# A change to a kernel

A Trainium2 kernel in raw Bass. Each change is traced through the code before it is run; then its result is given, and at the end why.

## The inputs

From the reference program:

~~~python
D_MODEL = 1024
BATCH = 1
SEQ = 256
DEPTH = 2
D_MIX = D_MODEL
GROUP_W = D_MIX // 4
MLA_HEADS = 4
MLA_NOPE = 64
MLA_ROPE = 32
MLA_V = GROUP_W // MLA_HEADS
MLA_Q_LORA = 192
MLA_KV_LORA = 128
ML_HEADS = 4
ML_DH = GROUP_W // ML_HEADS
ML_CHUNK = 64
SC_CH = GROUP_W
SC_WIDTH = 3
DF_HEADS = 4
DF_V = GROUP_W // DF_HEADS
DF_DK = DF_V // 2
Q_BLOCK = 128
ROPE_THETA = 10000.0
N_EXPERTS = 16
N_GROUPS = 4
E_PER_GROUP = N_EXPERTS // N_GROUPS
TOPK_GROUPS = 1
TOP_K = 2
D_EXPERT = 256
DN_ALPHA = (2 * DEPTH) ** 0.25
DN_BETA = (8 * DEPTH) ** -0.25
LN_EPS = 1e-5
RMS_EPS = 1e-6
IN_SIZES = (
    MLA_Q_LORA, MLA_KV_LORA, MLA_ROPE,
    GROUP_W, GROUP_W, GROUP_W, ML_HEADS, ML_HEADS, GROUP_W,
    SC_CH, SC_CH, SC_CH,
    2 * DF_HEADS * DF_DK, 2 * DF_HEADS * DF_DK, DF_HEADS * DF_V,
)
IN_COLS = sum(IN_SIZES)
kernel_name = "hybrid_mla_mlstm_conv_diffattn_grouped_moe"
_drawn_inputs = setup_inputs
def setup_inputs(seed: int = 0) -> dict:
    key = jax.random.key(seed)
    ks = iter(jax.random.split(key, 32))
    f32 = jnp.float32
    L = DEPTH
    def nrm(shape, scale):
        return jax.random.normal(next(ks), shape, f32) * scale
    def gain(shape):
        return 1.0 + nrm(shape, 0.02)
    return {
        "x": nrm((BATCH, SEQ, D_MODEL), 1.0),
        "c": nrm((BATCH, D_MODEL), 1.0),
        "w_ada": nrm((L, D_MODEL, 6 * D_MODEL), 0.5 * D_MODEL ** -0.5),
        "b_ada": nrm((L, 6 * D_MODEL), 0.02),
        "w_in": nrm((L, D_MODEL, IN_COLS), D_MODEL ** -0.5),
        "mla_g_q": gain((L, MLA_Q_LORA)),
        "mla_g_kv": gain((L, MLA_KV_LORA)),
        "mla_w_uq": nrm((L, MLA_Q_LORA, MLA_HEADS * (MLA_NOPE + MLA_ROPE)), MLA_Q_LORA ** -0.5),
        "mla_w_ukv": nrm((L, MLA_KV_LORA, MLA_HEADS * (MLA_NOPE + MLA_V)), MLA_KV_LORA ** -0.5),
        "ml_b_i": nrm((L, ML_HEADS), 0.1),
        "ml_b_f": jnp.linspace(3.0, 6.0, ML_HEADS, dtype=f32)[None, :] + nrm((L, ML_HEADS), 0.1),
        "sc_w": nrm((L, SC_WIDTH, SC_CH), SC_WIDTH ** -0.5),
        "df_lq1": nrm((L, DF_DK), 0.1),
        "df_lk1": nrm((L, DF_DK), 0.1),
        "df_lq2": nrm((L, DF_DK), 0.1),
        "df_lk2": nrm((L, DF_DK), 0.1),
        "df_g": gain((L, DF_V)),
        "w_out": nrm((L, D_MIX, D_MODEL), DN_BETA * D_MIX ** -0.5),
        "ln1_g": gain((L, D_MODEL)),
        "ln1_b": nrm((L, D_MODEL), 0.02),
        "w_router": nrm((D_MODEL, N_EXPERTS), D_MODEL ** -0.5),
        "b_router": nrm((N_EXPERTS,), 0.01),
        "w1": nrm((L, N_EXPERTS, D_MODEL, D_EXPERT), D_MODEL ** -0.5),
        "w3": nrm((L, N_EXPERTS, D_MODEL, D_EXPERT), D_MODEL ** -0.5),
        "w2": nrm((L, N_EXPERTS, D_EXPERT, D_MODEL), DN_BETA * D_EXPERT ** -0.5),
        "ln2_g": gain((L, D_MODEL)),
        "ln2_b": nrm((L, D_MODEL), 0.02),
    }
def setup_inputs(seed=0):
    import zlib
    import numpy as np
    out = dict(_drawn_inputs(seed))
    spreads = {}
    factors = {'mla_g_q': 8.0,
     'mla_g_kv': 8.0,
     'mla_w_uq': 2.813,
     'ml_b_i': 3.382,
     'df_lq1': 5.457,
     'df_lk1': 4.554,
     'df_lq2': 8.0,
     'df_lk2': 6.02,
     'df_g': 8.0}
    for name, (base, spread) in spreads.items():
        noise = np.random.default_rng([zlib.crc32(name.encode()), seed]).standard_normal(out[name].shape)
        drawn = base * np.exp(spread * noise) if base else spread * noise
        out[name] = __import__('jax').numpy.asarray(drawn.astype(out[name].dtype))
    for name, factor in factors.items():
        out[name] = (out[name] * factor).astype(out[name].dtype)
    return out
~~~

## The kernel

This version passes the check below. Parts that the changes do not touch are left out, as marked.

~~~python
import math
from collections import namedtuple
from contextlib import ExitStack
import concourse.bass as bass
import numpy as np
from concourse import mybir
F32 = mybir.dt.float32
F32R = mybir.dt.float32r
BF16 = mybir.dt.bfloat16
I32 = mybir.dt.int32
ENG = mybir.EngineType
ALU = mybir.AluOpType
ACT = mybir.ActivationFunctionType
AX = mybir.AxisListType
P = 128
D = 1024
S = 256
NT = S // P
KC = D // P
DEPTH = 2
Q_LORA, KV_LORA, ROPE, NOPE = 192, 128, 32, 64
QK = NOPE + ROPE
NH = 4
# ... lines 24 to 26 left out
N_EXP, N_GRP = 16, 4
MOD_W = 32
F_EXP = 256
# ... lines 30 to 37 left out
W_WIDTH = 264
# ... lines 39 to 41 left out
N_SLOTS = 10
W_RAW = ((0, 1, 2, 3), (6, 7, 3, 8, 9))
W_HIGH = ((7, 8, 9), (2, 0, 1))
W_OUT_HIGH = (4, 5, 6, 7)
W_OUT_PIECES = 4
Y_ORDER = (4, 5, 0, 1, 6, 7, 2, 3)
E_RAW = (4, 5, 6, 7, 3)
E_HIGH = (0, 1, 2)
E_DOWN = (8, 9)
N_CHUNKS = 2 * N_EXP
E_WORDS = KC * F_EXP
ADA_W = 1024
ADA_SLOTS = 3
ADA_OPEN = 9
ADA_COLS = 6 * D
ADA_EARLY = 5
ADA_REUSED = 4
def ada_tiles():
# ... lines 60 to 65 left out
    for l in range(DEPTH):
# ... lines 67 to 70 left out
        if l == 0:
            add("next_late", nxt[ADA_EARLY:])
    where, loads, newest, newest_section = [], [0] * ADA_OPEN, [None] * ADA_OPEN, {}
    start = 0
    for i, (l, k, m, ring) in enumerate(tiles):
# ... lines 76 to 81 left out
        newest[buf], newest_section[l, m] = i, i
        previous = ring
# ... lines 84 to 93 stand in the diff
COUNTS = 64
CAP = P
N_ARENA = 11080
C_GQ, C_GKV, C_DFG, C_L, C_BI, C_BF, C_SC = 0, 192, 320, 384, 512, 513, 514
N_CUR = 520
K_COS, K_SIN, K_PRIO, K_LI = 0, 2 * ROPE, 4 * ROPE, 4 * ROPE + N_EXP
# ... lines 100 to 106 stand in the diff
    return 0.8 - 0.6 * math.exp(-0.3 * l)
def shape_constants():
    inv = (1.0 / (np.float32(10000.0) ** (np.arange(0, ROPE, 2, dtype=np.float32) / np.float32(ROPE)))).astype(np.float32)
    ang = np.arange(S, dtype=np.float32)[:, None] * inv[None, :]
# ... lines 111 to 115 left out
    c[:, K_PRIO:K_PRIO + N_EXP] = np.arange(N_EXP, 0, -1)
    for l in range(DEPTH):
# ... lines 118 to 126 left out
def build(nc, a, out):
    ctx = ExitStack()
    with ctx:
        def sb(name, shape, dt=F32):
            return ctx.enter_context(nc.sbuf_tensor(name, shape, dt))
        def sem(name):
            return ctx.enter_context(nc.semaphore(name))
        bank = [ctx.enter_context(nc.psum_tensor(f"bank{i}", [P, 512], F32)) for i in range(8)]
        slot_bytes, u_bytes = 4 * KC * W_WIDTH, 4 * KC * S
        slots_at = -(-nc.sbuf_base // 32) * 32
        u_at = slots_at + N_SLOTS * slot_bytes
# ... lines 138 to 144 stand in the diff
            return [at(f"{name}{i}", shape, slots_at + i * slot_bytes, dt) for i in range(N_SLOTS)]
        w_ring = in_slots("w_ring", [P, KC, W_WIDTH])
        w_lo = in_slots("w_lo", [P, KC, W_WIDTH], F32R)
        w_hi = in_slots("w_hi", [P, KC, W_WIDTH], F32R)
        e_ring = in_slots("e_ring", [P, E_WORDS])
        e_lo = in_slots("e_lo", [P, E_WORDS], F32R)
        e_hi = in_slots("e_hi", [P, E_WORDS], F32R)
        uT = at("uT", [P, KC, S], u_at)
        u_hi = at("u_hi", [P, KC, S], u_at, F32R)
        to_slot_r = at("to_slot_r", [P, NT, N_GRP * CAP], u_at, F32R)
        from_slot = at("from_slot", [P, NT, N_GRP * CAP], u_at + 4 * NT * N_GRP * CAP, F32R)
        gate_row = at("gate_row", [P, 2, D], gate_at)
        u_lo = at("u_lo", [P, KC, S], gate_at, F32R)
# ... lines 158 to 162 left out
        yg_at = us_at + 4 * KC * N_GRP * CAP
        yg_hi = at("yg_hi", [P, D], yg_at, F32R)
        yg_lo = at("yg_lo", [P, D], yg_at + 4 * D, F32R)
        xn_hi = at("xn_hi", [P, NT, D], yg_at, F32R)
# ... lines 167 to 172 stand in the diff
        ada_ring = [sb(f"ada_ring{i}", [P, ADA_W]) for i in range(ADA_SLOTS)]
# ... lines 174 to 180 stand in the diff
        const = sb("const", [P, N_CONST])
        ident_mask = sb("ident_mask", [P, 2 * P])
        im_bf = sb("im_bf", [P, 4 * P], BF16)
        head_r = sb("head_r", [NH, NH], F32R)
        rows_hi, rows_lo = sb("rows_hi", [NH, 384], F32R), sb("rows_lo", [NH, 384], F32R)
        w_rt = sb("w_rt", [P, KC, N_EXP])
        b_rt = sb("b_rt", [P, N_EXP])
        c_col = sb("c_col", [P, KC])
        mcol = sb("mcol", [P, 2, 2, KC])
        st = sb("st", [P, NT, 2, 6])
        mv = sb("mv", [P, NT, 2])
# ... lines 192 to 195 left out
        def attention_buffer(*dims):
            lo = arena_used[0]
# ... lines 198 to 208 left out
        zG = sb("zG", [P, NT, 8])
        sig_o = attention_buffer(NT, GW)
        m_v = attention_buffer(NT, GW)
        mqT = attention_buffer(2, S)
        mkT = attention_buffer(2, S)
        conv_at = arena_used[0]
        conv = attention_buffer(1540)
        cbT = attention_buffer(2, S)
        kvn = attention_buffer(NT, NH * 2 * DV)
        qf = attention_buffer(NT, NH * QK)
        kf = attention_buffer(NT, NH * QK)
# ... lines 220 to 226 stand in the diff
        den = sb("den", [P, NT, NH])
        rden = sb("rden", [P, NT, NH])
        lam = sb("lam", [P, 8])
        score = sb("score", [P, NT, N_EXP])
        gates = sb("gates", [P, NT, N_EXP])
        rt = sb("rt", [P, 264])
        group_bf = sb("group_bf", [P, NT, N_GRP], BF16)
        before_bf = sb("before_bf", [P, P], BF16)
        ones_bf = sb("ones_bf", [P, P], BF16)
        path = sb("path", [1, 1], I32)
# ... lines 237 to 268 left out
        acc_bias_rest = sem("acc_bias_rest")
        slot_in = [sem(f"slot_loaded{i}") for i in range(N_SLOTS)]
# ... lines 271 to 276 stand in the diff
        ln_in = sem("ln_in")
        entry_var, entry_rstd, entry_ready = sem("entry_var"), sem("entry_rstd"), sem("entry_ready")
# ... lines 279 to 320 left out
        rows_g = sem("rows_g")
        rows_g_out = sem("rows_g_out")
        row2_done, row2_out, cols2_in = sem("row2_done"), sem("row2_out"), sem("cols2_in")
# ... lines 324 to 352 left out
        moe_sems = [MoeSems(*[sem(f"{name}_{n}") for name in MOE_SEMS]) for n in range(DEPTH)]
# ... lines 354 to 368 left out
        def layer_view(l):
            def nth(of, n):
                return of, l * per_layer[of.name] + n
            return nth
# ... lines 373 to 376 left out
        arrivals, in_slot = {}, [0] * N_SLOTS
# ... lines 378 to 391 left out
        def _(sp):
# ... lines 393 to 396 left out
            def load_ada(i):
                l, k, m, buf, _, before, _ = ADA[i]
                if before is not None:
                    sp.wait_ge(ada_free, before + 1)
                if l > 0 and buf >= ADA_SLOTS:
                    sp.wait_ge(*layer_view(l - 1)(chunk_done, N_CHUNKS))
                sp.dma_start(ada_open[buf][:], ada[l, k, :, m * ADA_W:(m + 1) * ADA_W]).then_inc(ada_in_sem[buf], 16)
            def load_w(l, n):
                Y = layer_view(l)
                if l > 0 and n < len(W_RAW[l]):
                    slot, before = w_slot(l, n), layer_view(l - 1)
                    if slot in E_RAW:
                        sp.wait_ge(*before(chunk_done, max(c for c in range(N_CHUNKS) if E_RAW[c % len(E_RAW)] == slot) + 1))
                    else:
                        sp.wait_ge(*(before(down_done, N_EXP - 1) if slot == E_DOWN[0] else before(moe_done, 2 * NT)))
# ... lines 412 to 429 left out
            sp.dma_start(b_rt[:], a["b_router"].unsqueeze(0).to_broadcast([P, N_EXP])).then_inc(const_in, 16)
            def load_up(l, c):
                Y = layer_view(l)
                slot, e, h = E_RAW[c % len(E_RAW)], c // 2, c % 2
# ... lines 434 to 436 left out
                for q, name in enumerate(("w1", "w3")):
                    sp.dma_start(dst[:, q, :, :], a[name].rearrange("l e (p k) f -> l e p k f", k=KC)[
                        l, e, :, h * KC // 2:(h + 1) * KC // 2, :]).then_inc(slot_in[slot], 16)
            def load_down(l, e):
                if e >= 2:
                    sp.wait_ge(*layer_view(l)(down_done, e - 1))
                slot = E_DOWN[e % 2]
                sp.dma_start(e_ring[slot][:].rearrange("p (c n) -> p c n", c=2),
                             a["w2"].rearrange("l e (c p) n -> l e p c n", p=P)[l, e]).then_inc(slot_in[slot], 16)
            for l in range(DEPTH):
                Y = layer_view(l)
                if l > 0:
                    load_w(l, 0)
                for n in range(1, W_TILES):
                    load_w(l, n)
                    if n in ADA_BETWEEN:
                        for q in ADA_BETWEEN[n]:
                            load_ada(ADA_AT["rest", l] + q)
                sp.wait_ge(ada_free, ADA_AT["rest", l] + ADA_REST)
# ... lines 456 to 464 stand in the diff
                for e in range(N_EXP):
                    for c in (2 * e + 5, 2 * e + 6):
                        if c < N_CHUNKS:
                            load_up(l, c)
                    for i in ada_beside(l, e):
                        load_ada(i)
                    if 2 <= e + 1 < N_EXP:
# ... lines 472 to 474 left out
        def _(pool):
            nc.gpsimd.memset(mod_acc[:, 0:2 * D], 0.0).then_inc(acc_zero, 1)
            nc.gpsimd.memset(mod_acc[:, 2 * D:], 0.0).then_inc(acc_zero, 1)
# ... lines 478 to 491 left out
            for l in range(DEPTH):
                Y, M = layer_view(l), moe_sems[l]
                root(1, slice(0, 4))
                if l < DEPTH - 1:
                    pool.wait_ge(*Y(mcol_ready, 1))
                    nc.gpsimd.memset(mod_acc[:, 0:2 * D], 0.0).then_inc(acc_zero, 1)
                def out_low(s):
                    pool.wait_ge(*Y(out_hi_ready, (s + 1) * W_OUT_PIECES))
                    nc.gpsimd.tensor_tensor(w_lo[s][:, :, 0:256], w_ring[s][:, :, 0:256],
                                            w_hi[W_OUT_HIGH[s]][:].bitcast(F32)[:, :, 0:256], ALU.subtract).then_inc(out_lo_ready, 1)
# ... lines 502 to 507 left out
                if l < DEPTH - 1:
                    pool.wait_ge(*Y(row2_done, 4))
                    pool.wait_ge(*Y(rows_g, 6))
                    pool.wait_ge(*Y(chunk_done, N_CHUNKS - 2))
                    nc.gpsimd.memset(mod_acc[:, 2 * D:], 0.0).then_inc(acc_zero, 1)
# ... lines 513 to 517 left out
        def _(act):
            act.wait_ge(acc_zero, 1)
            act.dma_start(mod_acc[0:1, 0:2 * D], a["b_ada"][0:1, 0:2 * D]).then_inc(acc_bias, 16)
# ... lines 521 to 523 left out
            act.dma_start(mod_acc[0:1, 2 * D:], a["b_ada"][0:1, 2 * D:]).then_inc(acc_bias_rest, 16)
            def high_part(l, n):
                Y = layer_view(l)
                act.wait_ge(*arrivals["w", l, n])
                slot = w_high(l, n)
                if n >= W_HI:
                    act.wait_ge(*Y(z_done, 2 * (n - W_HI) + 2))
                elif l > 0:
                    last = max(c for c in range(N_CHUNKS) if E_HIGH[c % len(E_HIGH)] == slot)
                    act.wait_ge(*layer_view(l - 1)(chunk_done, last + 1))
                width = W_IN_TILES[n][1]
                nc.scalar.activation(w_hi[slot][:, :, 0:width], w_ring[w_slot(l, n)][:, :, 0:width],
                                     ACT.Copy).then_inc(hi_ready, 1)
            def up_high(l, c):
                Y = layer_view(l)
                act.wait_ge(*arrivals["up", l, c])
                slot = E_HIGH[c % len(E_HIGH)]
                if c < len(E_HIGH):
                    act.wait_ge(*Y(mix_done, W_OUT_TILES + 1 + slot))
# ... lines 543 to 548 stand in the diff
                        act.wait_ge(*Y(xt_done, (cols * NT + t) * KC + 4 * (k // 4) + 4))
                        act.wait_ge(*(Y(mcol_ready, 1) if cols == 0 else Y(cols2_in, 32)))
# ... lines 551 to 556 left out
            for l in range(DEPTH):
                Y, M = layer_view(l), moe_sems[l]
# ... lines 559 to 562 left out
                if l > 0:
                    act.wait_ge(acc_zero, 2 * l + 2)
                    act.dma_start(mod_acc[0:1, 2 * D:], a["b_ada"][l:l + 1, 2 * D:]).then_inc(acc_bias_rest, 16)
# ... lines 566 to 583 left out
                def ln_load(row, name):
                    act.dma_start(ln_gb[:, row, :], a[name][l:l + 1, :].to_broadcast([P, D])).then_inc(ln_in, 16)
# ... lines 586 to 592 left out
                def latents_out():
                    act.wait_ge(*Y(lat_t, 1))
                    nc.scalar.activation(pT0, bank[0][:, :], ACT.Copy).then_inc(lat_act, 1)
                def log_gates():
                    act.wait_ge(*Y(f_ready, 1))
                    nc.scalar.activation(rows[:, 1, :], rows[:, 1, :], ACT.Exp).then_inc(ac, 1)
                    act.wait_ge(*Y(ac, 1))
                    nc.scalar.activation(rows[:, 1, :], rows[:, 1, :], ACT.Ln, bias=1.0).then_inc(lf_ready, 1)
# ... lines 601 to 605 left out
                def d_out_all():
                    for t in range(NT):
                        act.wait_ge(*Y(d_t, t + 1))
                        nc.scalar.activation(dT[:, :, t * P:(t + 1) * P],
                                             bank[t][:, :].rearrange("p (b s) -> p b s", b=4), ACT.Copy).then_inc(d_out, 1)
# ... lines 611 to 618 left out
                def turned_queries_out():
                    for t in range(NT):
                        act.wait_ge(*Y(qk_t, t + 1))
                        nc.scalar.activation(qfT[:, :, t * P:(t + 1) * P],
                                             bank[4 + t][0:QK, :].rearrange("p (h s) -> p h s", h=NH), ACT.Copy).then_inc(qT_out, 1)
                for n, (_, width, kind) in enumerate(W_IN_TILES):
                    for half in range(2):
# ... lines 626 to 634 left out
                        else:
                            dst, scale = dest[kind](half)
                            nc.scalar.activation(dst, src[:, 0:width], ACT.Copy, scale=scale).then_inc(z_out, 1)
# ... lines 638 to 647 left out
                if l < DEPTH - 1:
                    act.wait_ge(acc_zero, 2 * l + 3)
                    act.dma_start(mod_acc[0:1, 0:2 * D], a["b_ada"][l + 1:l + 2, 0:2 * D]).then_inc(acc_bias, 16)
                def out_high(piece):
                    s, part = divmod(piece, W_OUT_PIECES)
                    if part == 0:
                        act.wait_ge(*arrivals["w", l, NW_IN + s])
                    ks = slice(part * KC // W_OUT_PIECES, (part + 1) * KC // W_OUT_PIECES)
                    nc.scalar.activation(w_hi[W_OUT_HIGH[s]][:, ks, 0:256], w_ring[s][:, ks, 0:256],
                                         ACT.Copy).then_inc(out_hi_ready, 1)
                act.wait_ge(*Y(acc_rest, 1))
                for at, m in enumerate(MAP_AT):
                    if at == 12:
                        act.wait_ge(*Y(conv_ready, 1))
                        nc.scalar.activation(u_hi[:, 4:6, :], cbT[:], ACT.Copy).then_inc(y_out_act, 1)
                    if at == 2:
                        for half in range(2):
                            act.wait_ge(*Y(rows_g, half + 1))
                            nc.scalar.activation(gate_row[:, 0, half * 512:(half + 1) * 512], bank[6 + half][:, :],
                                                 ACT.Copy).then_inc(rows_g_out, 1)
# ... lines 668 to 689 left out
                def row2_evict(q):
                    act.wait_ge(*Y(row2_done, q + 1))
# ... lines 692 to 701 left out
                for n, (b, c0) in enumerate(((4, 0), (5, 6), (6, 2))):
# ... lines 703 to 705 left out
                    nc.scalar.activation(u_hi[:, c0:c0 + 2, :], bank[b][:, :].rearrange("p (c s) -> p c s", c=2),
                                         ACT.Copy).then_inc(y_out_act, 1)
                ln_load(0, "ln1_g")
                ln_load(1, "ln1_b")
                def norm_high(t):
# ... lines 711 to 713 left out
                    nc.scalar.activation(xn_hi[:, t, :], xn[:, t, :], ACT.Copy).then_inc(xn_hi_ready, 1)
# ... lines 715 to 722 left out
                ln_load(1, "ln2_b")
                act.wait_ge(*Y(logits, NT))
# ... lines 725 to 730 stand in the diff
                                         scale=mcol[:, 1, 1, k:k + 1]).then_inc(us_hi_out, 1)
                act.wait_ge(*Y(path_ready, 1))
                crowded = nc.values_load(path[0:1, 0:1], engines=[ENG.Activation], min_val=0, max_val=1)
                def silu_out(step, b):
                    if step:
                        act.wait_ge(M.h_ready, step)
# ... lines 737 to 743 stand in the diff
                        act.wait_ge(*Y(rows_g, q + 3))
                        nc.scalar.activation(gate_row[:, 1, q * 256:(q + 1) * 256], bank[5][:, 256:512],
                                             ACT.Copy).then_inc(rows_g_out, 1)
                with act.If(crowded < 1):
                    def group_out(g):
                        act.wait_ge(*Y(down_done, 4 * g + 4))
                        for half in range(2):
                            nc.scalar.activation(yg_hi[:, half * 512:(half + 1) * 512], bank[6 + half][:, :],
                                                 ACT.Copy).then_inc(M.yg_hi, 1)
                    for e in range(N_EXP):
# ... lines 754 to 756 left out
                        if e == 0:
                            act.wait_ge(M.turned_back, 1)
                            nc.scalar.activation(from_slot[:, 0, :], bank[6][:, :], ACT.Copy).then_inc(M.from_act, 1)
                        if 2 * e + 3 < N_CHUNKS:
                            up_high(l, 2 * e + 3)
                        if e % 4 == 0 and e > 0:
                            group_out(e // 4 - 1)
# ... lines 764 to 769 stand in the diff
                        act.wait_ge(M.up_first, e + 1)
                        silu_out(2 * e, 4)
# ... lines 772 to 775 left out
                        if 2 * e + 3 < N_CHUNKS:
                            up_high(l, 2 * e + 3)
# ... lines 778 to 783 stand in the diff
                        act.dma_start(out[0, t * P:(t + 1) * P, :], x_sb[:, t, :]).then_inc(out_done, 16)
            act.wait_ge(out_done, 16 * NT)
        @block.vector
        def _(dve):
# ... lines 788 to 793 left out
            def ada_step(i):
                l, k, m, buf, nth, _, before = ADA[i]
                dve.wait_ge(ada_in_sem[buf], 16 * nth)
                if before is not None:
                    dve.wait_ge(ada_free, before + 1)
                part = mod_acc[:, m * ADA_W:(m + 1) * ADA_W]
                V.scalar_tensor_tensor(out=part, in0=ada_open[buf][:], scalar=c_col[:, k:k + 1], in1=part,
                                       op0=ALU.mult, op1=ALU.add).then_inc(ada_free, 1)
# ... lines 802 to 829 left out
            def rotate(src, dst, heads, dst_heads=None):
                n = NT * heads * ROPE
                h = ROPE // 2
                def table(c0, lo, hi):
                    return const[:, c0:c0 + NT * ROPE].rearrange("p (t r) -> p t r", t=NT)[:, :, lo:hi].unsqueeze(2).to_broadcast(
                        [P, NT, heads, hi - lo])
# ... lines 836 to 841 left out
                    r1 = r1.to_broadcast([P, NT, dst_heads, ROPE])
                    r2 = r2.to_broadcast([P, NT, dst_heads, ROPE])
# ... lines 844 to 852 stand in the diff
                    link(V.scalar_tensor_tensor(out=x_sb[:, t, part], in0=x_sb[:, t, part], scalar=ALPHA,
                                                in1=xn[:, t, part], op0=ALU.mult, op1=ALU.add))
# ... lines 855 to 857 left out
                link(V.scalar_tensor_tensor(out=xn[:, t, :], in0=x_sb[:, t, :], scalar=mv[:, t, 0:1], in1=ln_gb[:, 0, :],
                                            op0=ALU.subtract, op1=ALU.mult))
# ... lines 860 to 862 left out
            def entry_variance(t, done):
                for half in range(2):
                    V.bn_stats(st[:, t, half, :], x_sb[:, t, half * 512:(half + 1) * 512]).then_inc(entry_chain, 1)
                dve.wait_ge(entry_chain, done + 2)
                V.bn_aggr(mv[:, t, :], st[:, t, :, :].rearrange("p a b -> p (a b)")).then_inc(entry_chain, 1)
                dve.wait_ge(entry_chain, done + 3)
# ... lines 869 to 874 left out
            def w_low(l, n):
                dve.wait_ge(*layer_view(l)(hi_ready, n + 1))
                cols = (slice(None), slice(None), slice(0, W_IN_TILES[n][1]))
                V.tensor_tensor(w_lo[w_slot(l, n)][cols], w_ring[w_slot(l, n)][cols],
                                w_hi[w_high(l, n)][:].bitcast(F32)[cols], ALU.subtract).then_inc(lo_ready, 1)
            def up_low(l, c):
                dve.wait_ge(*layer_view(l)(e_hi_ready, c + 1))
# ... lines 882 to 887 stand in the diff
                    dve.wait_ge(c_ready, 1)
                    dve.wait_ge(acc_bias, 16)
                    for n in range(ADA_FIRST):
                        ada_step(n)
# ... lines 892 to 897 left out
                def low_part(t):
                    cols = (slice(None), slice(None), slice(t * P, (t + 1) * P))
                    V.tensor_tensor(u_lo[cols], u_raw[cols], u_hi[:].bitcast(F32)[cols], ALU.subtract).then_inc(u_split, 1)
# ... lines 901 to 957 left out
                V.tensor_copy(pT1, bank[1][0:Q_LORA - P, 0:S]).then_inc(lat_dve, 1)
# ... lines 959 to 961 left out
                V.tensor_tensor(rows[:, 1, :], rows[:, 0, :], rows[:, 1, :], ALU.min).then_inc(f_ready, 1)
# ... lines 963 to 1097 left out
                for p in range(NPAIR + 1):
# ... lines 1099 to 1109 left out
                    if p == 5:
                        diff_out(1)
                        dve.wait_ge(*Y(out_hi_ready, W_OUT_TILES * W_OUT_PIECES))
                        V.tensor_tensor(w_lo[3][:, :, 0:256], w_ring[3][:, :, 0:256],
                                        w_hi[W_OUT_HIGH[3]][:].bitcast(F32)[:, :, 0:256], ALU.subtract).then_inc(out_lo_last, 1)
                    if p == 6:
                        diff_squares()
                        dve.wait_ge(*Y(y_out_act, 1))
                        V.tensor_tensor(y_lo[:, 0:2, :], cbT[:], u_hi[:].bitcast(F32)[:, 4:6, :],
                                        ALU.subtract).then_inc(y_lo_ready, 1)
# ... lines 1120 to 1125 left out
                for n, c0 in enumerate((0, 6, 2)):
                    dve.wait_ge(*Y(y_out_act, n + 2))
                    V.tensor_tensor(y_lo[:, 2 * n + 2:2 * n + 4, :], bank[4 + n][:, :].rearrange("p (c s) -> p c s", c=2),
# ... lines 1129 to 1136 stand in the diff
                    if e == KC - 1:
                        dve.drain().then_inc(acc_last, 1)
                def norm_low(t):
                    dve.wait_ge(*Y(xn_hi_ready, t + 1))
                    dve.wait_ge(*Y(xt_done, (NT + t + 1) * KC))
                    V.tensor_tensor(xn_lo[:, t, :], xn[:, t, :], xn_hi[:, t, :].bitcast(F32), ALU.subtract).then_inc(xn_lo_ready, 1)
# ... lines 1143 to 1169 left out
                over, fits = rt[:, 251:252], rt[:, 252:253]
# ... lines 1171 to 1204 left out
                def choose_experts():
# ... lines 1206 to 1218 left out
                    V.tensor_tensor(gates[:], te(ws), pair_rows(wsum, N_EXP), ALU.mult).then_inc(gates_ready, 1)
                for k in range(KC + 1):
                    if k < KC:
                        dve.wait_ge(*Y(us_hi_out, k + 1))
                        V.scalar_tensor_tensor(out=us_rest[:, k, :], in0=bank[k][:, :], scalar=mcol[:, 1, 1, k:k + 1],
                                               in1=us_hi[:, k, :].bitcast(F32), op0=ALU.mult,
                                               op1=ALU.subtract).then_inc(us_diff, 1)
# ... lines 1226 to 1233 left out
                def hidden(step, gate, b):
                    dve.wait_ge(M.silu_done, step + 1)
                    if step:
# ... lines 1237 to 1242 stand in the diff
                            dve.wait_ge(M.yg_hi, 2 * g + half + 1)
                            part = slice(half * 512, (half + 1) * 512)
                            V.tensor_tensor(yg_lo[:, part], bank[6 + half][:, :], yg_hi[:, part].bitcast(F32),
                                            ALU.subtract).then_inc(M.yg_lo, 1)
                    dve.wait_ge(M.slot_gates, 1)
                    link(V.tensor_copy(gates_s, bank[5][:, F_EXP:F_EXP + N_EXP]))
                    for e in range(N_EXP):
                        hidden(e, gates_s[:, e:e + 1], 0 if e == 0 else 4)
                        if e == 0:
                            dve.wait_ge(M.turned_back, 2)
                            V.tensor_copy(from_slot[:, 1, :], bank[7][:, :]).then_inc(M.from_dve, 1)
                        if 2 * e + 3 < N_CHUNKS:
# ... lines 1255 to 1262 stand in the diff
                    nc.vector.sem_inc(v, 1)
                    dve.wait_ge(*Y(gates_ready, 1))
# ... lines 1265 to 1274 stand in the diff
                for t in range(NT):
                    post_norm(t, 1, lambda t, half: dve.wait_ge(*Y(moe_done, 2 * t + half + 1)), 7 + t,
                              lambda: dve.wait_ge(ln_in, 64 * l + 64)).then_inc(x_done, 1)
                    if l < DEPTH - 1:
# ... lines 1279 to 1285 left out
        def _(pe):
# ... lines 1287 to 1309 left out
            def w_step(l, n, half):
# ... lines 1311 to 1313 left out
                hi, lo = w_hi[w_high(l, n)], w_lo[w_slot(l, n)]
# ... lines 1315 to 1322 left out
                for k in range(KC):
                    for q, (u, wt) in enumerate(((u_hi, hi), (u_hi, lo), (u_lo, hi))):
                        first, final = k == 0 and q == 0, k == KC - 1 and q == 2
# ... lines 1326 to 1392 left out
            def gate_rows():
                pe.wait_ge(*Y(acc_rest, 1))
                pe.wait_ge(*Y(z_out, 24))
                for half in range(2):
                    c0 = 2 * D + half * 512
                    pe.matmul(bank[6 + half][:, :], ones, mod_acc[:, c0:c0 + 512], start=True,
                              stop=True).then_inc(rows_g, 1)
            def gate_rows_2(e, fits):
                q = e - KC - 2
                if 0 <= q < 4:
                    if q == 0:
                        pe.wait_ge(*Y(acc_last, 1))
                    pe.wait_ge(M.ht_out, e if fits else 2 * e + 1)
                    c0 = 5 * D + q * 256
                    pe.matmul(bank[5][:, 256:512], ones, mod_acc[:, c0:c0 + 256], start=True, stop=True).then_inc(rows_g, 1)
            def row_2(q):
                if q == 0:
                    pe.wait_ge(*Y(p_dve, 3))
                elif q == 2:
                    pe.wait_ge(*Y(p_dve, NH))
                c0 = 3 * D + q * 512
                pe.matmul(bank[q][:, :], ones, mod_acc[:, c0:c0 + 512], start=True, stop=True).then_inc(row2_done, 1)
            def causal(dst):
                then_free(pe.matmul(dst[:, 0:384], ident_bf, mask3_bf, start=True, stop=False))
            def scores(p):
# ... lines 1418 to 1425 left out
                if p < 6:
# ... lines 1427 to 1438 left out
                    for i in range(2):
                        pe.matmul(dst[i][:, P:384], q[i][:, P:S], k[i], start=False, stop=True).then_inc(s_done, 1)
                else:
# ... lines 1442 to 1454 left out
                    for i in range(2):
                        pe.matmul(bank[2 * i + 1][:, P:384], q[i][:, P:S], k[i], start=True, stop=True).then_inc(s_done, 1)
# ... lines 1457 to 1465 left out
            def values(at):
# ... lines 1467 to 1492 left out
                pe.matmul(dst[1], pT[:, S:384], v_[1], start=False, stop=True).then_inc(pv_done, 1)
# ... lines 1494 to 1503 left out
            def w_out_step(l, t, s):
                hi, lo = w_hi[W_OUT_HIGH[s]], w_lo[s]
# ... lines 1506 to 1565 left out
            def expert_up(l, e, tile, b, step, first, done):
                if step > 1:
                    pe.wait_ge(M.h_ready, step)
# ... lines 1569 to 1576 left out
                if step == 0:
                    pe.wait_ge(*Y(us_diff, b + 1))
                    for h in range(2):
                        hi, lo = chunk(h)
# ... lines 1581 to 1588 left out
                    for h in range(2):
                        hi, lo = chunk(h)
# ... lines 1591 to 1595 left out
                else:
                    for h in range(2):
                        hi, lo = chunk(h)
# ... lines 1599 to 1606 left out
                        for k in ks:
                            mm = product(us_hi, lo, k, stop=(k == KC - 1))
                        if done:
                            mm.then_inc(chunk_done, 1)
                if not done:
                    mm.then_inc(M.up_first, 1)
            def turn_hidden(step):
                pe.wait_ge(M.h_ready, step + 1)
                for c in range(2):
                    mm = pe.transpose(bank[5][:, c * P:(c + 1) * P], hid[:, c * P:(c + 1) * P], ident)
                mm.then_inc(M.h_turned, 1)
# ... lines 1618 to 1628 stand in the diff
                    mm.then_inc(down_done, 1)
            def turn_back():
                for t in range(NT):
                    for g in range(N_GRP):
                        mm = pe.transpose(bank[6 + t][:, g * CAP:(g + 1) * CAP], to_slot_r[:, t, g * CAP:(g + 1) * CAP].bitcast(F32), ident)
                    mm.then_inc(M.turned_back, 1)
            def gates_to_slots():
                pe.wait_ge(*Y(gates_ready, 1))
                for g in range(N_GRP):
                    for t in range(NT):
                        mm = pe.matmul(bank[5][:, F_EXP + 4 * g:F_EXP + 4 * (g + 1)], to_slot_r[:, t, g * CAP:(g + 1) * CAP].bitcast(F32),
                                       gates[:, t, 4 * g:4 * (g + 1)], start=(t == 0), stop=(t == NT - 1))
                mm.then_inc(M.slot_gates, 1)
            def scatter(g):
                if g == 0:
                    pe.wait_ge(M.from_act, 1)
                    pe.wait_ge(M.from_dve, 1)
                for t in range(NT):
                    for half in range(2):
                        if t == 0:
                            pe.wait_ge(M.yg_hi, 2 * g + half + 1)
                            pe.wait_ge(M.yg_lo, 2 * g + half + 1)
# ... lines 1651 to 1656 left out
            for l in range(DEPTH):
                Y, M = layer_view(l), moe_sems[l]
# ... lines 1659 to 1768 left out
~~~

## The check

Each version is built for the chip and then run in the instruction-level simulator with its race detector on. The run must end, and the outputs must be finite and agree with the reference within bounds. A version can fail by a data race, a semaphore race, a deadlock, NaN or inf, wrong values, a read of memory that it has not written, or a refusal by the build. The simulator fills memory that was never written with NaN and refuses most reads of bytes that still belong to an earlier tile. The race detector takes semaphore waits and drains, with what follows from them, as order. Queue order serves between TensorE's matmuls and transposes, except in the row-tile case below; on another engine it does not order a compute instruction's write after an earlier compute instruction's read, whatever the distance. It also counts as data races, when nothing orders them, two engines on one PSUM bank and 32-partition quadrant, reads included; two matmuls from different row tiles of one tiling mode into one bank and quadrant; and two Pool instructions in which different Q7 cores both read or both write the same 16 partitions, the cores being counted from each operand's start partition. A wait on an engine's compute instruction covers its earlier compute instructions. Most reads of SBUF or PSUM bytes last written under another tensor's name are refused, padding included.

## Change 1, to the kernel above

~~~diff
--- before.py
+++ after.py
@@ -84,10 +84,14 @@
     return where, begin
 ADA, ADA_AT = ada_tiles()
 ADA_FIRST, ADA_REST = 2 * KC, 3 * KC
+def ada_early(l):
+    first = ADA_AT["next"] if l < DEPTH - 1 else ADA_AT["last", l]
+    return range(first, first + ADA_EARLY)
 def ada_beside(l, e):
     late = ADA_FIRST - ADA_EARLY if l < DEPTH - 1 else 0
+    done = 0 if l < DEPTH - 1 else ADA_EARLY
     double = max(0, late - (N_EXP - KC))
-    lo = e + max(0, e - (N_EXP - double))
+    lo = done + e + max(0, e - (N_EXP - double))
     hi = lo + (2 if e >= N_EXP - double else 1)
     return range(ADA_AT["last", l] + lo, ADA_AT["last", l] + min(hi, KC + late))
 ADA_BETWEEN = {n: range(2 * (n - 1), 2 * n if n < NW_IN - 1 else ADA_REST) for n in range(1, NW_IN)}
@@ -100,7 +104,7 @@
 K_IOTA = K_LI + 2 * DEPTH
 K_PLAIN = K_IOTA + P
 N_CONST = K_PLAIN + NT * N_GRP
-MOE_SEMS = ("up_first silu_done h_ready h_turned ht_out yg_hi yg_lo turned_back from_act from_dve "
+MOE_SEMS = ("up_first silu_done h_ready h_turned ht_out ht_lo yg_hi yg_lo turned_back from_act from_dve "
             "slot_gates").split()
 MoeSems = namedtuple("MoeSems", MOE_SEMS)
 def lambda_init(l):
@@ -138,7 +142,8 @@
         gate_at = u_at + u_bytes
         arena_at = gate_at + u_bytes
         tmp_at = arena_at + 4 * N_ARENA
-        sb("stretch", [P, (tmp_at + 8 * D - nc.sbuf_base + 31) // 4 + 1])
+        mod_at = tmp_at + 8 * D
+        sb("stretch", [P, (mod_at + 4 * ADA_COLS - nc.sbuf_base + 31) // 4 + 1])
         def at(name, shape, offset, dt=F32):
             return nc.alloc_sbuf_tensor_at(name, shape, dt, offset=offset)
         def in_slots(name, shape, dt=F32):
@@ -167,6 +172,7 @@
         silu = at("silu", [P, F_EXP], yg_at + 8 * D)
         hid = at("hid", [P, F_EXP], yg_at + 8 * D + 4 * F_EXP)
         hT = at("hT", [P, F_EXP], yg_at + 8 * D + 8 * F_EXP)
+        hT_hi = at("hT_hi", [P, F_EXP], yg_at + 8 * D + 8 * F_EXP, F32R)
         assert yg_at + 8 * D + 12 * F_EXP <= tmp_at
         tmp = at("tmp", [P, 2 * D], tmp_at)
         xn_lo = at("xn_lo", [P, NT, D], tmp_at, F32R)
@@ -174,7 +180,9 @@
         ada_open = ada_ring + [at(f"ada_open{i}", [P, ADA_W], slots_at + 4 * slot_bytes + 4 * ADA_W * i)
                                for i in range(ADA_OPEN - ADA_SLOTS)]
         assert 4 * ADA_W * (ADA_OPEN - ADA_SLOTS) <= 3 * slot_bytes
-        mod_acc = sb("mod_acc", [P, ADA_COLS])
+        mod_acc = at("mod_acc", [P, ADA_COLS], mod_at)
+        down_hi = [at(f"down_hi{i}", [P, 2, D], mod_at + 8 * D * i, F32R) for i in range(2)]
+        down_lo = {slot: at(f"down_lo{slot}", [P, 2, D], slots_at + slot * slot_bytes, F32R) for slot in E_DOWN}
         x_sb = sb("x_sb", [P, NT, D])
         ln_gb = sb("ln_gb", [P, 2, D])
         cur = sb("cur", [P, N_CUR])
@@ -220,7 +228,10 @@
         y_lo = at("y_lo", [P, KC, S], arena_at + 4 * arena_used[0] + 16, F32R)
         dT = attention_buffer(4, S)
         prob = attention_buffer(3, 384)
-        rows = sb("rows", [NH, 4, S])
+        rows_at = -(-nc.sbuf_base // 32) * 32
+        rows_room = sb("rows_room", [P, 4 * S + 8])
+        rows = at("rows", [NH, 4, S], rows_at)
+        hT_lo = at("hT_lo", [P, F_EXP], rows_at, F32R)
         nr_em = sb("nr_em", [P, 2, NT, NH])
         nmax = sb("nmax", [P, 12, NT])
         ssum = sb("ssum", [P, 12, NT])
@@ -271,6 +282,7 @@
         w_free = sem("w_free")
         e_hi_ready, e_lo_ready = sem("e_hi_ready"), sem("e_lo_ready")
         chunk_done, down_done = sem("chunk_done"), sem("down_done")
+        down_hi_ready, down_lo_ready = sem("down_hi_ready"), sem("down_lo_ready")
         ada_in_sem = [sem(f"ada_loaded{i}") for i in range(ADA_OPEN)]
         ada_free = sem("ada_free")
         small_in = sem("small_in")
@@ -456,9 +468,8 @@
                 sp.wait_ge(*Y(w_free, NW_IN))
                 for e in range(2):
                     load_down(l, e)
-                if l < DEPTH - 1:
-                    for i in range(ADA_EARLY):
-                        load_ada(ADA_AT["next"] + i)
+                for i in ada_early(l):
+                    load_ada(i)
                 sp.wait_ge(*Y(mix_done, 2 * W_OUT_TILES))
                 for c in range(len(E_RAW)):
                     load_up(l, c)
@@ -543,6 +554,12 @@
                 else:
                     act.wait_ge(*Y(chunk_done, c - len(E_HIGH) + 1))
                 nc.scalar.activation(e_hi[slot][:], e_ring[E_RAW[c % len(E_RAW)]][:], ACT.Copy).then_inc(e_hi_ready, 1)
+            def down_high(l, e):
+                act.wait_ge(*arrivals["down", l, e])
+                if e >= 2:
+                    act.wait_ge(*layer_view(l)(down_done, e - 1))
+                nc.scalar.activation(down_hi[e % 2][:], e_ring[E_DOWN[e % 2]][:, 0:2 * D].rearrange("p (c n) -> p c n", c=2),
+                                     ACT.Copy).then_inc(down_hi_ready, 1)
             def evict_x(first_bank, cols, *tiles):
                 for t in tiles:
                     for k in range(KC if t == 0 and cols == 1 else KC // 2):
@@ -725,6 +742,11 @@
                 nc.scalar.activation(score[:], bank[0][:, 0:NT * N_EXP].rearrange("p (t e) -> p t e", t=NT),
                                      ACT.Sigmoid).then_inc(score_ready, 1)
                 up_high(l, 2)
+                split_down = l == DEPTH - 1
+                if split_down:
+                    act.wait_ge(*Y(row2_done, 4))
+                    act.wait_ge(*Y(rows_g, 2))
+                    down_high(l, 0)
                 for k in range(KC):
                     act.wait_ge(*Y(sorted_done, k + 1))
                     nc.scalar.activation(us_hi[:, k, :], bank[k][:, :], ACT.Identity, bias=mcol[:, 1, 0, k:k + 1],
@@ -737,7 +759,9 @@
                     nc.scalar.activation(silu[:], bank[b][:, 0:F_EXP], ACT.Silu).then_inc(M.silu_done, 1)
                 def turned_out(step):
                     act.wait_ge(M.h_turned, step + 1)
-                    nc.scalar.activation(hT[:], bank[5][:, 0:F_EXP], ACT.Copy).then_inc(M.ht_out, 1)
+                    if split_down and step:
+                        act.wait_ge(M.ht_lo, step)
+                    nc.scalar.activation((hT_hi if split_down else hT)[:], bank[5][:, 0:F_EXP], ACT.Copy).then_inc(M.ht_out, 1)
                 def gate_out(e):
                     q = e - KC - 2
                     if 0 <= q < 4:
@@ -764,6 +788,8 @@
                         turned_out(e)
                         if 2 * e + 4 < N_CHUNKS:
                             up_high(l, 2 * e + 4)
+                        if split_down and e + 1 < N_EXP:
+                            down_high(l, e + 1)
                     group_out(N_GRP - 1)
                 with act.If(crowded > 0):
                     for e in range(N_EXP):
@@ -778,6 +804,8 @@
                         turned_out(2 * e + 1)
                         if 2 * e + 4 < N_CHUNKS:
                             up_high(l, 2 * e + 4)
+                        if split_down and e + 1 < N_EXP:
+                            down_high(l, e + 1)
                 if l > DEPTH - 2:
                     for t in range(NT):
                         act.wait_ge(*Y(x_done, t + 1))
@@ -844,9 +872,9 @@
                 return V.tensor_tensor(dst, r1, r2, ALU.add)
             def post_norm(t, gate, half_done, nth, ln_wait):
                 for half in range(2):
-                    if t == 0 and half == 1 and gate == 0 and l < DEPTH - 1:
-                        for i in range(ADA_SLOTS, ADA_EARLY):
-                            ada_step(ADA_AT["next"] + i)
+                    if t == 0 and half == 1 and gate == 0:
+                        for i in ada_early(l)[ADA_SLOTS:]:
+                            ada_step(i)
                     half_done(t, half)
                     part = slice(half * 512, (half + 1) * 512)
                     link(V.tensor_tensor(xn[:, t, part], bank[2 * t + half][:, :], gate_row[:, gate, part], ALU.mult))
@@ -882,6 +910,11 @@
                 slot = E_RAW[c % len(E_RAW)]
                 V.tensor_tensor(e_lo[slot][:], e_ring[slot][:], e_hi[E_HIGH[c % len(E_HIGH)]][:].bitcast(F32),
                                 ALU.subtract).then_inc(e_lo_ready, 1)
+            def down_low(e):
+                dve.wait_ge(down_hi_ready, e + 1)
+                slot = E_DOWN[e % 2]
+                V.tensor_tensor(down_lo[slot][:], e_ring[slot][:, 0:2 * D].rearrange("p (c n) -> p c n", c=2),
+                                down_hi[e % 2][:].bitcast(F32), ALU.subtract).then_inc(down_lo_ready, 1)
             for l in range(DEPTH):
                 Y, M = layer_view(l), moe_sems[l]
                 if l < 1:
@@ -1129,8 +1162,8 @@
                                     u_hi[:].bitcast(F32)[:, c0:c0 + 2, :], ALU.subtract).then_inc(y_lo_ready, 1)
                 if l < DEPTH - 1:
                     dve.wait_ge(acc_bias, 16 * (l + 2))
-                    for i in range(ADA_SLOTS):
-                        ada_step(ADA_AT["next"] + i)
+                for i in ada_early(l)[:ADA_SLOTS]:
+                    ada_step(i)
                 def ada_steps(e):
                     for i in ada_beside(l, e):
                         ada_step(i)
@@ -1237,6 +1270,13 @@
                         dve.wait_ge(M.h_turned, step)
                     V.scalar_tensor_tensor(out=hid[:], in0=silu[:], scalar=gate, in1=bank[b][:, F_EXP:2 * F_EXP],
                                            op0=ALU.mult, op1=ALU.mult).then_inc(M.h_ready, 1)
+                split_down = l == DEPTH - 1
+                if split_down:
+                    down_low(0)
+                def hidden_low(step):
+                    if split_down:
+                        dve.wait_ge(M.ht_out, step + 1)
+                        V.tensor_tensor(hT_lo[:], bank[5][:, 0:F_EXP], hT_hi[:].bitcast(F32), ALU.subtract).then_inc(M.ht_lo, 1)
                 with dve.If(crowded < 1):
                     def group_out(g):
                         for half in range(2):
@@ -1255,8 +1295,11 @@
                             up_low(l, 2 * e + 3)
                         if e % 4 == 0 and e > 0:
                             group_out(e // 4 - 1)
+                        hidden_low(e)
                         if 2 * e + 4 < N_CHUNKS:
                             up_low(l, 2 * e + 4)
+                        if split_down and e + 1 < N_EXP:
+                            down_low(e + 1)
                         ada_steps(e)
                     group_out(N_GRP - 1)
                 with dve.If(crowded > 0):
@@ -1265,10 +1308,13 @@
                     for e in range(N_EXP):
                         for t in range(NT):
                             hidden(2 * e + t, gates[:, t, e:e + 1], 4)
+                            hidden_low(2 * e + t)
                         if 2 * e + 3 < N_CHUNKS:
                             up_low(l, 2 * e + 3)
                         if 2 * e + 4 < N_CHUNKS:
                             up_low(l, 2 * e + 4)
+                        if split_down and e + 1 < N_EXP:
+                            down_low(e + 1)
                         ada_steps(e)
                 if l < DEPTH - 1:
                     dve.drain().then_inc(acc_first, 1)
@@ -1618,11 +1664,21 @@
             def expert_down(l, e, step, banks, start, stop, signal):
                 pe.wait_ge(*arrivals["down", l, e])
                 pe.wait_ge(M.ht_out, step + 1)
-                w = e_ring[E_DOWN[e % 2]][:].rearrange("p (c n) -> p c n", c=2)
+                split_down = l == DEPTH - 1
+                if split_down:
+                    pe.wait_ge(down_hi_ready, e + 1)
+                    passes = ((hT_hi, down_hi[e % 2]), (hT_lo, down_hi[e % 2]), (hT_hi, down_lo[E_DOWN[e % 2]]))
+                else:
+                    passes = ((hT, e_ring[E_DOWN[e % 2]][:].rearrange("p (c n) -> p c n", c=2)),)
                 for half in range(2):
-                    for c in range(2):
-                        mm = pe.matmul(bank[banks[half]][:, :], hT[:, c * P:(c + 1) * P], w[:, c, half * 512:(half + 1) * 512],
-                                       start=(start and c == 0), stop=(stop and c == 1))
+                    for q, (h, w) in enumerate(passes):
+                        if half == 0 and q == 1:
+                            pe.wait_ge(M.ht_lo, step + 1)
+                        elif half == 0 and q == 2:
+                            pe.wait_ge(down_lo_ready, e + 1)
+                        for c in range(2):
+                            mm = pe.matmul(bank[banks[half]][:, :], h[:, c * P:(c + 1) * P], w[:, c, half * 512:(half + 1) * 512],
+                                           start=(start and c == 0 and q == 0), stop=(stop and c == 1 and q == len(passes) - 1))
                     if signal == moe_done:
                         mm.then_inc(moe_done, 1)
                 if signal == down_done:
~~~

### Trace

1. Diff, in order.
   - `ada_early`/`ada_beside`: five steps of the last layer's final ADA section move forward.
   - `MOE_SEMS`: gains `ht_lo`.
   - `mod_acc`: moves into the stretch at `mod_at`. `down_hi[0..1]` overlay it; `down_lo` overlays slots 8 and 9.
   - `hT_hi` overlays `hT`; `hT_lo` overlays `rows`.
   - New semaphores `down_hi_ready` and `down_lo_ready`.
   - SP loads `ada_early(l)` in both layers.
   - ACT: `down_high`, and `turned_out` writes `hT_hi`.
   - DVE: early ADA steps, `down_low`, and `hidden_low` (reads bank 5).
   - PE: `expert_down` runs three passes in layer 1.

2. ADA ranges. In layer 1, `late`=0, `double`=0 and `done`=5.
   - e=0 gives tile 5, e=2 gives tile 7, and e=3 gives range(8, 8), which is empty. Tiles 0 to 4 are early: three after the y_lo work, two in `post_norm`. All 8 run once, in list order.
   - Layer 0 keeps `done`=0, and `ada_early(0)` starts at "next" as before.
   - Each step after the first of its section accumulates behind `dve.wait_ge(ada_free, before + 1)`.
   - SP's fourth early load needs a ring buffer freed by the first early step, which DVE runs before `post_norm`, so no cycle forms.
   - `acc_last` still fires at e=7, after tile 7 at e=2. This closes.

3. `down_hi` over `mod_acc`. D=1024, so `down_hi[0]` is bytes 0..8191 (columns 0..2D) and `down_hi[1]` is columns 2D..4D.
   - Late readers: `gate_rows` reads 2D..3D, `row_2` reads 3D..5D, `gate_rows_2` reads 5D..6D.
   - Before `down_high(l, 0)`, ACT waits `row2_done` 4 and `rows_g` 2, which cover the first two readers and earlier PE work. The 5D..6D range lies outside the overlay and is still written and read under `mod_acc`.
   - Pool's printed later memsets sit under `l < DEPTH - 1`. This closes.

4. `down_lo` and the raw slot. `e_ring[slot][:, 0:2D]` is the whole 2048-word tile.
   - DVE writes `down_lo` in place after `down_hi_ready` e+1, so ACT's read of the raw tile is done.
   - SP's reload for e>=2 waits `down_done` e-1. That follows `expert_down(e-2)`, which itself waited `down_lo_ready` e-1.
   - `down_high` for e>=2 waits the same count before overwriting `down_hi[e%2]`. At e=2 it is `down_done` 1; at e=15 it is 14. The two counters are raw totals, but only layer 1 increments them. No stale pass is possible.

5. `rows` and `hT_lo`. `rows_room` holds 4128 bytes, and `rows` takes 4096 from a 32-byte boundary. `hT_lo` uses 1024 bytes per partition there, and DVE writes all 128 partitions before PE reads them. The `rows` readers belong to layer 1's attention, far behind the chain through `mix_done`. SBUF growth is a few tens of bytes.

6. `hT_hi` reuse. Could ACT overwrite it while DVE or PE still reads step-1? The wait `M.ht_lo, step` covers DVE. For PE, the passing code protected `hT` by `h_turned` step+1 alone, so `expert_down(step-1)` must precede `turn_hidden(step)` on PE. TensorE matmuls complete in program order, as the Trainium skill states in its TensorE page. The same edge covers `hT_lo`: DVE writes after `ht_out` step+1, which follows that `h_turned`.

7. Progress, fits branch.
   - At e=0: `hidden(0)`, turn, `turned_out(0)`, `hidden_low(0)`; ACT `up_high(4)` and `down_high(1)`; DVE `up_low(4)` and `down_low(1)`.
   - At e=4: ACT `group_out(0)` needs `down_done` 4. That needs `ht_lo` 4 and `down_lo_ready` 4, both issued by DVE before e=4.
   - At e=14: `down_high(15)` waits `down_done` 14, from `expert_down(13)`. At e=15 no further split is issued.
   - No cycle appears. In `expert_down`, the three passes carry start only at q=0, c=0 and stop at q=2, c=1.

8. Operand checks. `hidden_low` has one PSUM input, one SBUF input and an fp32r SBUF output. All three matmul pairs are fp32r on both sides. The down DVE subtraction has both inputs at partition 0. These are legal.

9. Bank 5. `hidden_low(step)` adds a DVE read of `bank[5][:, 0:F_EXP]` after `ht_out` step+1. Which accesses used `ht_out` as the end of bank 5's reading?
   - `turn_hidden(step+1)` waits `h_ready` step+2. DVE issues `hidden(step+1)` after `hidden_low(step)`, and a wait covers earlier instructions, so this one is ordered.
   - `gate_rows_2` writes `bank[5][:, 256:512]` for e=10..13, behind `pe.wait_ge(M.ht_out, e if fits else 2 * e + 1)`.
   - At e=10 in the fits branch it waits `ht_out` 10, which is ACT's eviction of step 9. That same value is exactly what releases `hidden_low(9)`: `dve.wait_ge(M.ht_out, step + 1)` with step=9. PE's write and DVE's read therefore start from one event, in one bank and all four quadrants. Different columns do not help: the Trainium skill's PSUM page says engines collide by bank and quadrant.

10. Does another edge order step 9's read before that write? `h_ready` 10 precedes `hidden_low(9)`, so it does not. `ht_lo` 10 would, and PE waits for it only inside `expert_down(9)`. The PE loop that places `gate_rows_2(10)` relative to `expert_down(9)` is left out. If `expert_down(9)` came first, it would already have waited `ht_out` 10 and the explicit wait would be redundant. The explicit wait therefore fits a placement before `expert_down(9)`, where nothing covers DVE.

11. The same gap reaches ACT: `gate_out(10)` reads bank 5 after `rows_g` 3, which `gate_rows_2` signals. Without `ht_lo` ahead of it, that ACT read is also unordered with `hidden_low(9)`. Layer 0 has no `hidden_low`, so the exposure begins in layer 1 at e=10.

12. Weighing. The overlays, counts and progress close. The remaining fault is the bank 5 pair at e=10..13, whose printed guard predates the second reader. It hinges on an unshown PE order, and the redundant-wait argument favours the unsafe one. The forecast is a data race on PSUM bank 5 between the `gate_rows_2` matmul and the `hidden_low` read. If `expert_down` comes first in the hidden loop, its `ht_lo` wait closes the pair and the version passes.

Verdict before the run: it fails with a data race (chance of passing: 45 in 100).

### Result

The version failed with a data race.

~~~text
PsumBankConflict: PSUM bank conflict (core 0): PE WRITE(bank5) and the earlier DVE READ(bank5) both use PSUM bank 5, partitions 0-31, and nothing orders them: the earlier instruction is DVE instruction #795 and engine PE is only synchronized with DVE instructions through #794.
Prior Instruction I-4347 : DVE TensorTensor wait:S[ht_out_1]>=10 out=[dt.float32r@hT_lo_141_set:[[256, 128], [1, 256]]] in=[dt.float32@bank5_set:[[512, 128], [1, 256]], dt.float32@hT_hi_125_set:[[256, 128], [1, 256]]] op=AluOpType.subtract  update:S[ht_lo_1]++1
Current Instruction I-9759 :  PE Matmult wait:S[ht_out_1]>=10 out=[dt.float32@bank5_set+256:[[512, 128], [1, 256]]] in=[dt.float32@mod_acc_134_set+5120:[[6144, 128], [1, 256]], dt.float32@ident_mask_set+128:[[256, 128], [1, 128]]] start_tensor_calc=True stop_tensor_calc=True tile_size=(128, 128) tile_position=(0, 0)  update:S[rows_g]++1
~~~

## Trying a fix

Steps 9 and 10 found this: `gate_rows_2` at `e` 10 writes bank5 behind `ht_out_1` >= 10, the count that also releases DVE #795 in `hidden_low(9)`; PE is ordered only through DVE #794. PE must additionally wait for the matching `ht_lo` count in the split layer.

~~~diff
--- before.py
+++ after.py
@@ -1450,4 +1450,6 @@
                         pe.wait_ge(*Y(acc_last, 1))
                     pe.wait_ge(M.ht_out, e if fits else 2 * e + 1)
+                    if l == DEPTH - 1:
+                        pe.wait_ge(M.ht_lo, e if fits else 2 * e + 1)
                     c0 = 5 * D + q * 256
                     pe.matmul(bank[5][:, 256:512], ones, mod_acc[:, c0:c0 + 256], start=True, stop=True).then_inc(rows_g, 1)
~~~

The subtraction that raises `ht_lo` to the awaited count is the last DVE read of bank 5 before the row matmul. `rows_g` carries that order to `gate_out`, and the next subtraction waits for a later `turned_out`. DVE needs only `ht_out` for it, already awaited at the same count, so no new cycle is expected in either branch. The unprinted PE order and the crowded branch, where `hidden_low` precedes `up_low`, remain the main risks. Chance of passing: 85 in 100.

The patched version passed the check.

The run confirms that the added `ht_lo` wait removes the conflict in the branch the simulator took; the patched version was not run on a chip. It cures the fault. At `e` 10 to 13 of the fits branch PE now holds the row matmul, and the matmuls queued behind it, until the previous `hidden_low` is done. Layer 0 keeps its old guard, which suffices there. The message's count of 10 belongs to the fits branch, so the crowded count, `2 * e + 1`, is supported by the printed code alone.

## Why change 1 failed

The rule is the check's own: two engines on one PSUM bank and 32-partition quadrant race unless something orders them, reads included, whatever the columns. Before the change, ACT's eviction in `turned_out` was the only read of a step's turned tile in bank 5, so its `ht_out` increment was a sufficient guard for that read. `hidden_low` adds a DVE read of the same tile that the increment does not cover.

A chip would be harmed if the two overlap: the Trainium skill's PSUM page says colliding reads mostly return wrong data and `PSUM_COLLISION` is raised, even at disjoint columns.

The trace in hindsight. The forecast was right, and step 9 decided it. Step 10 rested on a left-out PE loop and argued from redundancy that the matmul comes before `expert_down(9)`; the message settles that no `ht_lo` 10 wait lay ahead of it. Step 11 rests on the unprinted place of `gate_out`; in the patched version `rows_g` 3 follows the `ht_lo` 10 wait, so that read is ordered after `hidden_low(9)`. Step 2's ring-buffer claim and step 7's freedom from deadlock also lean partly on left-out lines; the passing run completes with them unchanged, for the branch it took.

To carry over. When a change adds a second engine's read of a PSUM bank, find every access by another engine to that bank in the same quadrants, reads included and whatever the columns, and check that something orders the two. Where the other access comes later, what it waits for must cover the new read's own completion, not just the event that releases that read.
